# A change to a kernel

A Trainium2 kernel in raw Bass. Each change is traced through the code before it is run; then its result is given, and at the end why.

## The inputs

From the reference program:

~~~python
D_MODEL = 1024
BATCH = 1
SEQ = 256
DEPTH = 2
DEC_BATCH = 8
DEC_SEQ = 4
PAST_LEN = 1024
PAGE_SIZE = 128
HEAD_DIM = 64
N_HEADS = D_MODEL // HEAD_DIM
H_SB = N_HEADS // 2
H_MOBA = N_HEADS - H_SB
MOBA_BLOCK = 256
MOBA_TOPK = 3
NSA_HQ = N_HEADS
NSA_HKV = 4
NSA_GROUP = NSA_HQ // NSA_HKV
CMP_BLOCK = 32
CMP_STRIDE = 16
CMP_HIDDEN = 256
SLC_BLOCK = 64
SLC_TOPK = 16
WINDOW = 512
D_FF = ((8 * D_MODEL + 3 * 256 - 1) // (3 * 256)) * 256
ROPE_THETA = 10000.0
NORM_EPS = 1e-6
SB_QBLOCK = 128
GATHER_QBLOCK = 16
N_EVEN = (DEPTH + 1) // 2
N_ODD = DEPTH // 2
EVEN_IN = 3 * N_HEADS * HEAD_DIM
ODD_IN = NSA_HQ * HEAD_DIM + 6 * NSA_HKV * HEAD_DIM + 3 * NSA_HQ
NEG_BIG = -1e30
FORCE_SCORE = 1e9
kernel_name = 'hybrid_stickbreak_moba_nsa_step'
_drawn_inputs = setup_inputs
def setup_inputs(seed: int = 0) -> dict:
    key = jax.random.key(seed)
    ks = jax.random.split(key, 24)
    n_pages = PAST_LEN // PAGE_SIZE
    n_pool = (5 * DEC_BATCH * n_pages + 3) // 4
    win_eff = min(WINDOW, PAST_LEN)
    f32 = jnp.float32
    def nrm(k, shape, scale=1.0):
        return jax.random.normal(k, shape, f32) * scale
    def gain(k, shape):
        return 1.0 + 0.02 * jax.random.normal(k, shape, f32)
    page_table = jax.random.permutation(ks[0], n_pool)[:DEC_BATCH * n_pages].reshape(DEC_BATCH, n_pages).astype(jnp.int32)
    return {
        'x_prompt': nrm(ks[1], (BATCH, SEQ, D_MODEL)),
        'x_sample': nrm(ks[2], (DEC_BATCH, DEC_SEQ, D_MODEL)),
        'cache_kv0': nrm(ks[3], (N_EVEN, n_pool, PAGE_SIZE, 2, N_HEADS, HEAD_DIM)),
        'cache_kv1': nrm(ks[4], (N_ODD, n_pool, PAGE_SIZE, 4, NSA_HKV, HEAD_DIM)),
        'state_win': nrm(ks[5], (N_ODD, DEC_BATCH, win_eff, 2, NSA_HKV, HEAD_DIM)),
        'page_table': page_table,
        'g_mix0': gain(ks[6], (N_EVEN, D_MODEL)),
        'w_in0': nrm(ks[7], (N_EVEN, D_MODEL, EVEN_IN), D_MODEL ** -0.5),
        'g_q0': gain(ks[8], (N_EVEN, HEAD_DIM)),
        'g_k0': gain(ks[9], (N_EVEN, HEAD_DIM)),
        'w_out0': nrm(ks[10], (N_EVEN, N_HEADS * HEAD_DIM, D_MODEL), (N_HEADS * HEAD_DIM) ** -0.5),
        'g_mix1': gain(ks[11], (N_ODD, D_MODEL)),
        'w_in1': nrm(ks[12], (N_ODD, D_MODEL, ODD_IN), D_MODEL ** -0.5),
        'g_q1': gain(ks[13], (N_ODD, HEAD_DIM)),
        'g_k1': gain(ks[14], (N_ODD, 3, HEAD_DIM)),
        'cmp_pe': nrm(ks[15], (N_ODD, 2, CMP_BLOCK, HEAD_DIM), 0.1),
        'cmp_w1': nrm(ks[16], (N_ODD, 2, CMP_BLOCK * HEAD_DIM, CMP_HIDDEN), (CMP_BLOCK * HEAD_DIM) ** -0.5),
        'cmp_w2': nrm(ks[17], (N_ODD, 2, CMP_HIDDEN, HEAD_DIM), CMP_HIDDEN ** -0.5),
        'w_out1': nrm(ks[18], (N_ODD, NSA_HQ * HEAD_DIM, D_MODEL), (NSA_HQ * HEAD_DIM) ** -0.5),
        'g_ffn': gain(ks[19], (DEPTH, D_MODEL)),
        'w_gu': nrm(ks[20], (DEPTH, D_MODEL, 2 * D_FF), D_MODEL ** -0.5),
        'w_down': nrm(ks[21], (DEPTH, D_FF, D_MODEL), D_FF ** -0.5),
    }
def setup_inputs(seed=0):
    import zlib
    import numpy as np
    out = dict(_drawn_inputs(seed))
    spreads = {}
    factors = {'g_mix0': 2.722,
     'g_q0': 8.0,
     'g_k0': 5.224,
     'g_mix1': 2.819,
     'g_q1': 8.0,
     'g_k1': 4.141,
     'g_ffn': 2.985,
     'cmp_pe': 4.449}
    for name, (base, spread) in spreads.items():
        noise = np.random.default_rng([zlib.crc32(name.encode()), seed]).standard_normal(out[name].shape)
        drawn = base * np.exp(spread * noise) if base else spread * noise
        out[name] = __import__('jax').numpy.asarray(drawn.astype(out[name].dtype))
    for name, factor in factors.items():
        out[name] = (out[name] * factor).astype(out[name].dtype)
    return out
~~~

## The kernel

This version passes the check below. Parts that the changes do not touch are left out, as marked.

~~~python
from contextlib import ExitStack
import concourse.bass as bass
from concourse import mybir
import numpy as np
F32 = mybir.dt.float32
I32 = mybir.dt.int32
ALU = mybir.AluOpType
ACT = mybir.ActivationFunctionType
AX = mybir.AxisListType.X
P = 128
D = 1024
KD = D // P
TP, NB, NQ = 256, 8, 4
TS = NB * NQ
T = TP + TS
PAST, PAGE = 1024, 128
NPG = PAST // PAGE
HD, NH, NKV = 64, 16, 4
DFF = 2816
FT = DFF // P
# ... lines 21 to 23 left out
KVW = NKV * HD
WIN = 512
NWB = WIN // P
NCS = PAST // 16 - 1
NCP = TP // 16 - 1
CH = 256
# ... lines 30 to 50 left out
    half = HD // 2
# ... lines 52 to 75 left out
    at, off = 0, {}
    for name, a in c.items():
        off[name] = (at, a.shape[1])
        at += a.shape[1]
    return np.ascontiguousarray(np.concatenate(list(c.values()), 1).astype(np.float32)), off
def trunk(nc, off, x_prompt, x_sample, cache_kv0, cache_kv1, state_win, page_table, w_in0, w_out0, w_in1, w_out1,
# ... lines 82 to 84 left out
    with ctx:
        def sb(name, cols, dt=F32, rows=P):
            return ctx.enter_context(nc.sbuf_tensor(name, [rows, cols], dt))
        def sem(name):
            return ctx.enter_context(nc.semaphore(name))
        hT = sb("hT", KD * T)[:].rearrange("p (k t) -> p k t", t=T)
        xT = sb("xT", KD * T)[:].rearrange("p (k t) -> p k t", t=T)
        oT = xT
# ... lines 93 to 99 stand in the diff
        big = sb("big", 2 * 8 * 512)
        KT = big[:].rearrange("p (b i n) -> p b i n", b=2, i=8)
# ... lines 102 to 104 left out
        R = sb("rows", 4 * RW)[:].rearrange("p (r n) -> p r n", r=4)
        pq = sb("pq", 2944)
        qb0 = pq[:, 0:2048].rearrange("p (b i c) -> p b i c", b=NB, i=8)
# ... lines 108 to 115 stand in the diff
        vcp = sb("vcp", KVW)
        w2 = sb("w2", 4 * HD)[:].rearrange("p (k h n) -> p k h n", k=2, h=2)
        ct = sb("ct", sum(n for _, n in off.values()))
        gc = sb("gc", 4 * KD)
        gr = sb("gr", 6 * HD)
        pec = sb("pec", 32)
# ... lines 122 to 128 stand in the diff
        gp = sb("gp", NH * 6)[:].rearrange("p (h n) -> p h n", h=NH)
        gs = sb("gs", 12)[:].rearrange("p (g n) -> p g n", g=4)
        st = sb("st", 96)
        osm = sb("osm", 2 * HD)[:].rearrange("p (b n) -> p b n", b=2)
        ps = [ctx.enter_context(nc.psum_tensor(f"ps{i}", [P, 512], F32)) for i in range(8)]
        def C(name, a=0, b=None, rows=P):
            o, n = off[name]
            return ct[0:rows, o + a:o + (n if b is None else b)]
        zero = C("causal", P, P + 1)
        ident = C("ident")
        def rep(ap, axis, n):
            a = ap.unsqueeze(axis)
# ... lines 141 to 147 stand in the diff
        n_ps = [sem(f"meansq{i}") for i in range(4)]
        n_rc = [sem(f"recip{i}") for i in range(4)]
        n_rs = [sem(f"rstd{i}") for i in range(4)]
        n_x = [sem(f"normed{i}") for i in range(4)]
        L2 = range(2)
        in_p, in_e, in_q = ([sem(f"{n}{i}") for i in L2] for n in ("in_done", "in_kept", "in_sample_kept"))
        q_rc, q_rs, q_d = [sem(f"qk_recip{i}") for i in L2], [sem(f"qk_rstd{i}") for i in L2], [sem(f"roped{i}") for i in L2]
        t_p, t_e = [sem(f"qk_turned{i}") for i in L2], [sem(f"qk_kept{i}") for i in L2]
        a_s, a_g, a_m = [sem(f"pscores{i}") for i in L2], sem("psigmoids"), [sem(f"pmax{i}") for i in L2]
        a_e, a_w, a_t = [sem(f"pexp{i}") for i in L2], [sem(f"pweights{i}") for i in L2], [sem(f"pturned{i}") for i in L2]
        a_te, a_pv, a_oe = [sem(f"pkept{i}") for i in L2], [sem(f"pvdone{i}") for i in L2], [sem(f"pokept{i}") for i in L2]
        qb_z, qb_d = [sem(f"qb_zero{i}") for i in L2], [sem(f"qb_ready{i}") for i in L2]
        k_p, k_a, k_d = ([sem(f"{n}{i}") for i in range(3)] for n in ("k_turned", "k_kept_act", "k_kept_dve"))
        k_s, k_n = [sem(f"dscores{i}") for i in L2], [sem(f"dnew{i}") for i in L2]
        r_sg, r_ps = sem("dsigmoids"), [sem(f"scores_read{i}") for i in L2]
        r_m, r_e = [sem(f"dmax{i}") for i in L2], [sem(f"dexp{i}") for i in L2]
        r_w, r_t, r_te = [sem(f"dweights{i}") for i in L2], [sem(f"dturned{i}") for i in L2], [sem(f"dkept{i}") for i in L2]
        v_c, v_x = [sem(f"pv_chunk{i}") for i in L2], [sem(f"heads_picked{i}") for i in L2]
        v_t, v_e = [sem(f"o_turned{i}") for i in L2], [sem(f"o_kept{i}") for i in L2]
        i_m, i_e, i_w, i_p = sem("cmp_max"), sem("cmp_exp"), sem("cmp_probs"), sem("importance")
        i_r = sem("importance_read")
        c_b, c_be, c_h, c_he, c_w, c_we = (sem(n) for n in ("cmp_bias", "cmp_bias_kept", "cmp_hidden", "cmp_silu", "cmp_out", "cmp_kept"))
        p_h, p_he, p_w, p_we = (sem(n) for n in ("pcmp_hidden", "pcmp_silu", "pcmp_out", "pcmp_kept"))
        g_s, g_d, g_l, g_p = sem("gates_done"), sem("gates_stored"), sem("gates_rows"), sem("gates_prompt")
        o_p, o_e = [sem(f"out_done{i}") for i in L2], [sem(f"out_added{i}") for i in L2]
# ... lines 173 to 179 stand in the diff
                 [(0, 0, 8, 2), (1, 512, 8, 2), (2, NQ1, 4, 3), (3, NQ1 + 2 * KVW, 4, 4), (4, NQ1 + 4 * KVW, 4, 5)])
        def full_chunks(l, pos):
# ... lines 182 to 184 left out
        w1_h = cmp_w1[0].rearrange("k (i p) n -> p k i n", p=P)
        plan = []
        def slot_view(s, a, b, **kw):
# ... lines 188 to 209 stand in the diff
            plan.append((("w1", k), p_h, 2 * (k + 1)))
        order = [("k1", 0), ("k1", 1)]
# ... lines 212 to 214 left out
            order += [("v1", 2 * g), ("v1", 2 * g + 1)]
        for kind, b in order:
# ... lines 217 to 223 stand in the diff
            s = i % SLOTS
            fill[s] += 16 * n_dmas(e[0])
            place[e[0]], landed[e[0]] = s, fill[s]
        def take(eng, *name):
            s = place[name]
            eng.wait_ge(s_slot[s], landed[name])
            return ring[:, s, :]
# ... lines 231 to 245 stand in the diff
                                             max_val=cache_kv0.shape[1] - 1), 1)
# ... lines 247 to 257 stand in the diff
                    sp.wait_ge(freed, value)
# ... lines 259 to 295 left out
                for dst, src in jobs:
                    if isinstance(src, tuple):
                        c, b, pg, part = src
                        src = c[page(b, pg), :, part, :].rearrange("g s n -> (g s) n")
                    sp.dma_start(dst, src).then_inc(s_slot[s], 16)
        @block.tensor
        def _(pe):
            mm = nc.tensor.matmul
# ... lines 304 to 310 stand in the diff
                        last = turn(ps[2 * t + j][:, i * P:i * P + WT[t]],
                                    proj[0:WT[t], t, (4 * j + i) * P:(4 * j + i + 1) * P], WT[t])
                    last.then_inc(x_t, 1)
            def mean_rows(i):
                pe.wait_ge(n_sq[i], KD)
# ... lines 316 to 351 left out
            def turn_qk(l, lo, hi):
# ... lines 353 to 357 left out
                for i in range(lo, hi):
# ... lines 359 to 362 left out
                    for j, a in enumerate(cols):
                        last = turn(ps[i % 6][:, j * P:j * P + WT[t]], proj[0:WT[t], t, a:a + P], WT[t])
                    last.then_inc(t_p[l], 1)
# ... lines 366 to 373 stand in the diff
                    mm(ps[h % 2][:, P:3 * P], q[:, P:2 * P], k[:, 0:2 * P], start=True, stop=True).then_inc(a_s[0], 1)
                def turn_w(h):
                    pe.wait_ge(a_w[0], h + 1)
# ... lines 377 to 381 left out
                def values(h):
# ... lines 383 to 387 left out
                    mm(o, proj[:, 0, v:v + HD], pair_first(PTp[:, h % 2, 0:384]), start=True, stop=False)
                    mm(o[:, P:2 * P], proj[:, 1, v:v + HD], PTp[:, h % 2, 256:384], start=False, stop=True).then_inc(a_pv[0], 1)
# ... lines 390 to 399 stand in the diff
                return x[:, 0:256]
            def decode_k0():
                pe.wait_ge(qb_d[0], 1)
                for cc in range(17):
                    if cc < 16:
                        src = take(pe, "k0", cc // 2, cc % 2)
# ... lines 406 to 431 left out
            def turn_o(l, i):
                pe.wait_ge(v_x[l], i + 1)
                if i >= 1:
                    pe.wait_ge(v_e[l], i)
# ... lines 436 to 474 stand in the diff
                    for j in range(4):
# ... lines 476 to 481 left out
            def ffn(l):
# ... lines 483 to 498 left out
                for n in range(8):
                    cg, kh = n // 2, n % 2
                    src = take(pe, "down", l, n)[:, 0:11 * 256].rearrange("p (k n) -> p k n", k=11)
                    if cg >= 2 and kh == 0:
                        pe.wait_ge(d_e[l], 2 * (cg - 1))
                    for j in range(2):
                        for k in range(11):
# ... lines 506 to 564 stand in the diff
                    for hf in range(2):
# ... lines 566 to 570 left out
                hv = hidp.rearrange("p j (h n) -> p j h n", h=NKV)
# ... lines 572 to 580 left out
            def prompt1():
                def scores(h):
                    if h >= 2:
                        pe.wait_ge(a_m[1], h - 1)
                    hb, kv = 64 * (h % 2), h // 4
                    q = qT[hb:hb + 64, h // 2, :]
                    A, B = ps[2 * (h % 2)], ps[2 * (h % 2) + 1]
                    for br, bank in ((0, A), (1, B)):
                        k = kT[hb:hb + 64, 4 * br + kv, :]
                        mm(bank[:, 0:P], q[:, 0:P], k[:, 0:P], start=True, stop=True)
                        mm(bank[:, P:3 * P], q[:, P:2 * P], k[:, 0:2 * P], start=True, stop=True)
                    for t in range(2):
                        last = mm(A[:, 384 + t * NCP:384 + (t + 1) * NCP], q[:, t * P:(t + 1) * P], kcp[hb:hb + 64, kv, :],
                                  start=True, stop=True)
                    last.then_inc(a_s[1], 1)
# ... lines 596 to 606 left out
                def values(h):
# ... lines 608 to 614 left out
                    for br in range(2):
                        v = NQ1 + (3 + 2 * br) * KVW + kv * HD
                        mm(o, proj[:, 0, v:v + HD], X[:, br * 384:br * 384 + 256], start=False, stop=False)
                        last = mm(o[:, P:2 * P], proj[:, 1, v:v + HD], X[:, br * 384 + 256:br * 384 + 384], start=False, stop=br == 1)
                    last.then_inc(a_pv[1], 1)
# ... lines 620 to 629 stand in the diff
                if g >= 1:
                    pe.wait_ge(r_ps[1], g)
                for b2 in range(2):
                    b = 2 * g + b2
                    lo = 64 * b2
# ... lines 635 to 665 left out
            def decode_v1(g):
# ... lines 667 to 684 left out
                for b2 in range(2):
# ... lines 686 to 696 left out
                    mm(o, PT1[0:NCS, 14, lo:lo + 64], vc[0:NCS, b, :], start=False, stop=True).then_inc(v_c[1], 1)
# ... lines 698 to 700 left out
            pe.wait_ge(q_d[0], 6)
# ... lines 702 to 715 stand in the diff
            turn_qk(1, 0, 6)
# ... lines 717 to 742 left out
        def _(act):
            f = nc.scalar.activation
            def copy(out, in_):
                return f(out, in_, ACT.Copy)
# ... lines 747 to 855 left out
            def rows0(g):
                act.wait_ge(k_s[0], 64 * (g + 1))
                act.wait_ge(k_n[0], 4 * (g + 1))
                if g:
                    act.wait_ge(r_t[0], 6 * g)
                for row, s in ((0, SC), (1, -SC)):
                    for j in range(2):
                        f(R[:, row, j * 512:(j + 1) * 512], ps[j][:, :], ACT.Sigmoid, scale=s)
                    last = f(R[:, row, PAST:PAST + TS], ps[4][:, 0:32], ACT.Sigmoid, scale=s)
                last.then_inc(r_sg, 1)
                act.wait_ge(r_m[0], g + 1)
                f(R[:, 3, 0:PAST + TS], R[:, 3, 0:PAST + TS], ACT.Exp, scale=SC, bias=st[:, 40:41],
                  accum_out=st[:, 41:42]).then_inc(r_e[0], 1)
            def keep_o(l, i):
                act.wait_ge(v_t[l], i + 1)
                for b2 in range(2):
                    v = ps[4][0:64, P + 64 * b2:P + 64 * b2 + 64].rearrange("p (i e q) -> p i e q", e=2, q=NQ)
                    c = TP + (2 * i + b2) * NQ
                    for e in range(2):
                        last = copy(oT[e * 64:e * 64 + 64, :, c:c + NQ], v[:, :, e, :])
                last.then_inc(v_e[l], 1)
            def keep_p0(g):
# ... lines 878 to 884 stand in the diff
                        last = copy(PT0[0:TS, y, 8, :], v[0:TS, 0, :])
                    last.then_inc(r_te[0], 1)
            def ffn(l):
                act.wait_ge(n_rc[2 * l + 1], 1)
                f(rst, R[:, 3, T:2 * T], ACT.Sqrt).then_inc(n_rs[2 * l + 1], 1)
                for j in range(FT):
                    a = (j % 2) * T
                    act.wait_ge(u_g[l], j + 1)
# ... lines 893 to 920 stand in the diff
                    W, b = R[:, h % 3, :], 24 * (h % 3)
# ... lines 922 to 962 left out
            def keep_p1(g):
                for i in range(4):
# ... lines 965 to 968 left out
                    else:
# ... lines 970 to 976 stand in the diff
            prompt0()
# ... lines 978 to 993 stand in the diff
                last = f(gates[0:WT[t], t, :], proj[0:WT[t], t, N1 - 48:N1], ACT.Sigmoid)
            last.then_inc(g_s, 1)
            for j in range(4):
                act.wait_ge(p_h, j + 1)
                f(hidp[:, j, :], ps[j][:, 0:NKV * NCP], ACT.Silu, bias=cb[:, j:j + 1]).then_inc(p_he, 1)
# ... lines 999 to 1027 left out
        def _(dve):
            v = nc.vector
            chained = [0]
            def link(ins):
                chained[0] += 1
                ins.then_inc(ch, 1)
                dve.wait_ge(ch, chained[0])
# ... lines 1035 to 1163 left out
            def pick(l, i):
                H = (8, NKV)[l]
                dve.wait_ge(v_c[l], (4 * (i + 1), 2 * (i + 1))[l])
                if i >= 2:
                    dve.wait_ge(v_t[l], i - 1)
                A = R[:, 2, 512:512 + H * HD]
                link(tt(A.rearrange("p (h d) -> p h d", h=H), ps[5][:, 0:H * HD].rearrange("p (h d) -> p h d", h=H),
                        rep(C(f"head{l}"), 2, HD), ALU.mult))
                v.reduce_sum(osm[:, i % 2, :], A.rearrange("p (h d) -> p d h", h=H), AX).then_inc(v_x[l], 1)
# ... lines 1173 to 1176 left out
            def ffn(l):
                norm_cols(2 * l + 1)
                for j in range(FT):
                    a = (j % 2) * T
                    dve.wait_ge(u_p[l], j + 1)
                    if j >= 2:
                        dve.wait_ge(u_a[l], j - 1)
# ... lines 1184 to 1228 stand in the diff
                v.tensor_copy(vcp[0:NCP, :], ps[4][0:NCP, 0:KVW]).then_inc(p_we, 1)
                dve.wait_ge(g_s, 1)
# ... lines 1231 to 1256 left out
                def second(h):
                    W, b, parts = views(h)
                    dve.wait_ge(a_e[1], h + 1)
                    link(v.reciprocal(st[:, b + 18:b + 24], st[:, b + 12:b + 18]))
                    link(tt(st[:, b + 18:b + 24], st[:, b + 18:b + 24], gp[:, h, :], ALU.mult))
                    for x, lo, hi, step in parts:
                        last = tt(x, x, rep(st[:, b + 18 + lo:b + 18 + hi:step], 2, x.shape[2]), ALU.mult)
                    last.then_inc(a_w[1], 1)
# ... lines 1265 to 1291 left out
            def rows1(g):
# ... lines 1293 to 1313 left out
                ts(st[:, 56:58], st[:, 48:50], -SC, None, ALU.mult).then_inc(r_m[1], 1)
                dve.wait_ge(r_e[1], g + 1)
                link(v.reciprocal(st[:, 48:50], st[:, 58:60]))
# ... lines 1317 to 1338 stand in the diff
            dve.wait_ge(g_l, 64)
# ... lines 1340 to 1351 left out
        def _(pool):
# ... lines 1353 to 1387 left out
            for p in range(8):
                for e in range(2):
                    h = 2 * (p % 4) + e
# ... lines 1391 to 1396 stand in the diff
            nc.gpsimd.memset(pq[:, 0:1024], 0.0).then_inc(qb_z[1], 1)
# ... lines 1398 to 1438 left out
def kernel(**inputs):
# ... lines 1440 to 1442 left out
    table, off = constants()
# ... lines 1444 to 1451 left out
    args = [nc.dram_tensor("in_" + n, a.shape, mybir.dt.from_np(a.dtype), kind="ExternalInput").ap() for n, a in arrays.items()]
    args += [nc.dram_tensor(f"out_{i}", s, F32, kind="ExternalOutput").ap() for i, s in enumerate(_OUTS)]
    args.append(nc.dram_tensor("gate_scratch", (NB, NH, NQ, 3), F32, kind="Internal").ap())
# ... lines 1455 to 1457 left out
~~~

## The check

Each version is built for the chip and then run in the instruction-level simulator with its race detector on. The run must end, and the outputs must be finite and agree with the reference within bounds. A version can fail by a data race, a semaphore race, a deadlock, NaN or inf, wrong values, a read of memory that it has not written, or a refusal by the build. The simulator fills memory that was never written with NaN and refuses most reads of bytes that still belong to an earlier tile.

## Change 1, to the kernel above

~~~diff
--- before.py
+++ after.py
@@ -93,7 +93,10 @@
         ring = sb("ring", SLOTS * SLOTW)[:].rearrange("p (s n) -> p s n", s=SLOTS)
         proj_t = sb("proj", 3 * N0)
         proj = proj_t[:].rearrange("p (t n) -> p t n", t=3)
-        w1r = proj_t[:, 0:2 * 16 * CH].rearrange("p (k i n) -> p k i n", k=2, i=16)
+        def w1r(k, i):
+            m = 16 * k + i
+            t, c = (m // 8, m % 8) if m < 24 else ((m - 24) // 4, 8 + m % 4)
+            return proj[:, t, c * CH:(c + 1) * CH]
         qT = sb("qT", KD * T)[:].rearrange("p (k t) -> p k t", t=T)
         kT = sb("kT", KD * T)[:].rearrange("p (k t) -> p k t", t=T)
         x2T, sqT = qT, kT
@@ -108,8 +111,9 @@
         PT0 = pq[:, 0:2304].rearrange("p (y c n) -> p y c n", y=2, c=9)
         qb1 = pq[:, 0:1024].rearrange("p (b i c) -> p b i c", b=NB, i=2)
         PT1 = pq[:, 1024:2944].rearrange("p (j n) -> p j n", j=15)
-        hid = pq[:, 1024:1024 + 4 * 252].rearrange("p (j n) -> p j n", j=4)
-        hidp = pq[:, 1024:1024 + 4 * 60].rearrange("p (j n) -> p j n", j=4)
+        pew = pq[:, 2304:2304 + 2 * CH]
+        hid = pq[:, 2304:2304 + 2 * 252].rearrange("p (j n) -> p j n", j=2)
+        hidp = pq[:, 2304:2304 + 4 * 60].rearrange("p (j n) -> p j n", j=4)
         kc = sb("kc", NB * 2 * NCS)[:].rearrange("p (b i n) -> p b i n", b=NB, i=2)
         vc = sb("vc", NB * KVW)[:].rearrange("p (b n) -> p b n", b=NB)
         kcp = sb("kcp", NKV * NCP)[:].rearrange("p (h n) -> p h n", h=NKV)
@@ -122,7 +126,8 @@
         cb = sb("cb", 4)
         rt = sb("rt", 3)
         rst = R[:, 3, 0:T]
-        smp = sb("smp", 2 * P)[:].rearrange("p (b n) -> p b n", b=2)
+        smp_t = sb("smp", 2 * P)
+        smp = smp_t[:].rearrange("p (b n) -> p b n", b=2)
         pages = sb("pages", NB * NPG, I32, 1)
         ss = sb("ss", 3 * 28)[:].rearrange("p (t n) -> p t n", t=3)
         gates = sb("gates", 3 * 48)[:].rearrange("p (t n) -> p t n", t=3)
@@ -141,7 +146,7 @@
             shape = list(a.shape)
             shape[axis] = n
             return a.broadcast_to(shape)
-        s_page, s_x, s_const, s_kv, s_out, s_w1 = (sem(n) for n in ("s_page", "s_x", "s_const", "s_kv", "s_out", "s_w1"))
+        s_page, s_x, s_first, s_const, s_kv, s_out, s_w1 = (sem(n) for n in ("s_page", "s_x", "s_first", "s_const", "s_kv", "s_out", "s_w1"))
         s_slot = [sem(f"s_slot{i}") for i in range(SLOTS)]
         x_t, x_e, y_t, y_e = sem("x_turned"), sem("x_kept"), sem("y_turned"), sem("y_kept")
         n_sq = [sem(f"squares{i}") for i in range(4)]
@@ -173,7 +178,7 @@
         u_p, u_g, u_u, u_a, u_e = ([sem(f"{n}{i}") for i in L2] for n in ("gu_done", "g_scaled", "u_scaled", "silu_done", "act_kept"))
         c_a = sem("pe_times_w1")
         d_p, d_e = [sem(f"down_done{i}") for i in L2], [sem(f"down_added{i}") for i in L2]
-        ch = sem("vector_chain")
+        ch, pch = sem("vector_chain"), sem("pool_chain")
         nin = [[min(512, n - c) for c in range(0, n, 512)] for n in (N0, N1)]
         IN_ORDER = ([1, 3, 0, 2, 4, 5], [0, 1, 2, 3, 5, 4])
         ROPED = ([(1, 512, 8, 0), (3, 1536, 8, 1)],
@@ -188,22 +193,40 @@
             return ring[:, s, a:b]
         for i, n in enumerate(IN_ORDER[0]):
             plan.append((("in", 0, n), in_p[0], 3 * (i + 1)))
+        plan.insert(1, (("late",), None, 0))
         for cc in range(16):
             plan.append((("k0", cc // 2, cc % 2), k_p[0], 8 * (cc + 1)))
-        for cc in range(16):
-            plan.append((("v0", cc // 2, cc % 2), v_c[0], cc + 1))
+            if cc in (2, 3):
+                plan.append((("w1r", cc - 2), None, 0))
+        steps, nc_steps = [], 0
+        for b in range(NB):
+            if b % 4 == 0:
+                steps.append(("turn", b // 4))
+            for half in range(2):
+                steps.append(("v", b, half))
+                if b >= 1:
+                    for _ in range(4):
+                        steps.append(("c", nc_steps))
+                        nc_steps += 1
+            if b % 2 == 1:
+                steps.append(("pick", b // 2))
+                if b >= 3:
+                    steps.append(("back", b // 2 - 1))
+        steps += [("c", n) for n in range(nc_steps, 8 * (NB + 1))]
+        steps.append(("back", 3))
+        for step in steps:
+            if step[0] == "v":
+                plan.append((("v0", step[1], step[2]), v_c[0], 2 * step[1] + step[2] + 1))
+            elif step[0] == "c" and step[1] % 8 == 0 and step[1] // 8 < NB:
+                plan.append((("cmp", step[1] // 8), k_p[1], step[1] + 8))
         def ffn_plan(l):
             for n in range(2):
                 plan.append((("out", l, n), o_p[l], 4 * (n + 1)))
             for n in range(FT // 2):
                 plan.append((("gu", l, n), u_p[l], 2 * (n + 1)))
-                if l == 0 and n == 4:
-                    plan.append((("w1r",), None, 0))
             for n in range(8):
                 plan.append((("down", l, n), d_p[l], n + 1))
         ffn_plan(0)
-        for b in range(NB):
-            plan.append((("cmp", b), k_p[1], 8 * (b + 1)))
         for i, n in enumerate(IN_ORDER[1]):
             plan.append((("in", 1, n), in_p[1], 3 * (i + 1)))
         for k in range(2):
@@ -217,7 +240,7 @@
             plan.append(((kind, b),) + ((k_p[2], 6 * (b + 1)) if kind == "k1" else (v_c[1], b + 1)))
         ffn_plan(1)
         place, landed, fill = {}, {}, [0] * SLOTS
-        ringed = [e for e in plan if e[0] != ("w1r",)]
+        ringed = [e for e in plan if e[2]]
         def n_dmas(name):
             return {"k0": 4, "v0": 4, "gu": 2, "cmp": NPG, "k1": NPG + 1, "v1": NPG + 1}.get(name[0], 1)
         for i, e in enumerate(ringed):
@@ -231,15 +254,18 @@
         block = ctx.enter_context(nc.Block())
         @block.sync
         def _(sp):
-            sp.dma_start(pages[:], page_table.rearrange("b n -> (b n)").unsqueeze(0)).then_inc(s_page, 16)
-            sp.dma_start(ct[:], consts).then_inc(s_const, 16)
+            n_first = off["group"][0]
+            sp.dma_start(ct[:, 0:n_first], consts[:, 0:n_first]).then_inc(s_first, 16)
             for t in range(2):
                 sp.dma_start(proj[:, t, 0:D], x_prompt[0, t * P:(t + 1) * P, :]).then_inc(s_x, 16)
             sp.dma_start(proj[0:TS, 2, 0:D], x_sample.rearrange("b q d -> (b q) d")).then_inc(s_x, 16)
-            sp.dma_start(gc[:], gcol).then_inc(s_const, 16)
-            sp.dma_start(gr[:], grow).then_inc(s_const, 16)
-            sp.dma_start(pec[:], pecol).then_inc(s_const, 16)
-            sp.dma_start(w2[:, :, :, :], cmp_w2[0].rearrange("k (h p) n -> p k h n", p=P)).then_inc(s_const, 16)
+            sp.dma_start(gc[:], gcol).then_inc(s_first, 16)
+            sp.dma_start(pages[:], page_table.rearrange("b n -> (b n)").unsqueeze(0)).then_inc(s_page, 16)
+            def late_constants():
+                sp.dma_start(ct[:, n_first:], consts[:, n_first:]).then_inc(s_const, 16)
+                sp.dma_start(gr[:], grow).then_inc(s_const, 16)
+                sp.dma_start(pec[:], pecol).then_inc(s_const, 16)
+                sp.dma_start(w2[:, :, :, :], cmp_w2[0].rearrange("k (h p) n -> p k h n", p=P)).then_inc(s_const, 16)
             sp.wait_ge(s_page, 16)
             def page(b, pg):
                 return bass.ds(sp.value_load(pages[0:1, b * NPG + pg:b * NPG + pg + 1], min_val=0,
@@ -247,11 +273,21 @@
             i = 0
             for name, _, _ in plan:
                 kind = name[0]
+                if kind == "late":
+                    late_constants()
+                    continue
                 if kind == "w1r":
-                    sp.wait_ge(o_p[0], 1)
-                    sp.wait_ge(s_kv, 48)
-                    sp.dma_start(w1r[:, 0], w1_h[:, 0]).then_inc(s_w1, 16)
-                    sp.dma_start(w1r[:, 1], w1_h[:, 1]).then_inc(s_w1, 16)
+                    if name[1] == 0:
+                        sp.wait_ge(t_p[0], 12)
+                        sp.wait_ge(s_kv, 48)
+                        for t in range(3):
+                            sp.dma_start(proj[:, t, 0:8 * CH].rearrange("p (i n) -> p i n", n=CH),
+                                         w1_h[:, t // 2, 8 * (t % 2):8 * (t % 2) + 8, :]).then_inc(s_w1, 16)
+                    else:
+                        sp.wait_ge(a_pv[0], NH)
+                        for t in range(2):
+                            sp.dma_start(proj[:, t, 8 * CH:12 * CH].rearrange("p (i n) -> p i n", n=CH),
+                                         w1_h[:, 1, 8 + 4 * t:12 + 4 * t, :]).then_inc(s_w1, 16)
                     continue
                 if i >= SLOTS:
                     _, freed, value = ringed[i - SLOTS]
@@ -304,7 +340,7 @@
             def turn(out, in_, rows=P):
                 return nc.tensor.transpose(out, in_, C("ident", 0, rows, rows))
             pe.wait_ge(s_x, 48)
-            pe.wait_ge(s_const, 80)
+            pe.wait_ge(s_first, 32)
             for t in range(3):
                 for j in range(2):
                     for i in range(4):
@@ -366,8 +402,10 @@
                 pe.wait_ge(t_e[l], hi)
             def prompt0():
                 def scores(h):
-                    if h >= 2:
-                        pe.wait_ge(a_w[0], h - 1)
+                    if h >= 10:
+                        pe.wait_ge(a_m[0], h - 9)
+                    elif h >= 2:
+                        pe.wait_ge(a_g, h - 1)
                     hb = 64 * (h % 2)
                     q, k = qT[hb:hb + 64, h // 2, :], kT[hb:hb + 64, h // 2, :]
                     mm(ps[h % 2][:, 0:P], q[:, 0:P], k[:, 0:P], start=True, stop=True)
@@ -390,10 +428,10 @@
                 scores(0)
                 scores(1)
                 for h in range(NH + 1):
+                    if h + 2 < NH:
+                        scores(h + 2)
                     if h < NH:
                         turn_w(h)
-                    if h + 2 < NH:
-                        scores(h + 2)
                     if h >= 1:
                         values(h - 1)
             def pair_first(x):
@@ -436,39 +474,35 @@
                 if l == 1:
                     pe.wait_ge(i_r, min(i + 3, 4))
                 turn(ps[4][0:64, P:2 * P], osm[:, i % 2, :]).then_inc(v_t[l], 1)
-            def decode_v0(g):
+            def turn_weights0(g):
                 pe.wait_ge(r_w[0], 2 * (g + 1))
                 for i in range(6):
                     y, c0 = i // 3, 4 * (i % 3)
                     n = g * 6 + i
-                    if n >= 2:
-                        pe.wait_ge(r_te[0], n - 1)
+                    if n >= 1:
+                        pe.wait_ge(r_te[0], n)
                     for c in range(c0, min(c0 + 4, 9)):
                         w = P if c < 8 else TS
-                        last = turn(ps[6 + i % 2][0:w, (c - c0) * P:(c - c0 + 1) * P], R[:, 3 * y, c * P:c * P + w])
+                        last = turn(ps[7][0:w, (c - c0) * P:(c - c0 + 1) * P], R[:, 3 * y, c * P:c * P + w])
                     last.then_inc(r_t[0], 1)
                 pe.wait_ge(r_te[0], 6 * (g + 1))
-                for bl in range(4):
-                    b = 4 * g + bl
-                    n = b // 2
-                    if bl % 2 == 0 and n >= 1:
-                        pe.wait_ge(v_x[0], n)
-                    for half in range(2):
-                        src = take(pe, "v0", b, half)
-                        for r in range(4):
-                            c = half * 4 + r
-                            for y in range(2):
-                                lo = (bl % 2) * 64 + y * 32
-                                last = mm(ps[5][lo:lo + 32, :], PT0[:, y, c, 32 * bl:32 * bl + 32],
-                                          src[:, r * D + y * 512:r * D + (y + 1) * 512], start=c == 0, stop=False)
-                        if half == 1:
-                            for y in range(2):
-                                lo = (bl % 2) * 64 + y * 32
-                                last = mm(ps[5][lo:lo + 32, :], PT0[0:TS, y, 8, 32 * bl:32 * bl + 32],
-                                          proj[0:TS, 2, 2 * D + y * 512:2 * D + (y + 1) * 512], start=False, stop=True)
-                        last.then_inc(v_c[0], 1)
-                    if bl % 2 == 1 and n >= 1:
-                        turn_o(0, n - 1)
+            def values0(b, half):
+                bl = b % 4
+                if b % 2 == 0 and half == 0 and b >= 2:
+                    pe.wait_ge(v_x[0], b // 2)
+                src = take(pe, "v0", b, half)
+                for r in range(4):
+                    c = half * 4 + r
+                    for y in range(2):
+                        lo = (bl % 2) * 64 + y * 32
+                        last = mm(ps[5][lo:lo + 32, :], PT0[:, y, c, 32 * bl:32 * bl + 32],
+                                  src[:, r * D + y * 512:r * D + (y + 1) * 512], start=c == 0, stop=False)
+                if half == 1:
+                    for y in range(2):
+                        lo = (bl % 2) * 64 + y * 32
+                        last = mm(ps[5][lo:lo + 32, :], PT0[0:TS, y, 8, 32 * bl:32 * bl + 32],
+                                  proj[0:TS, 2, 2 * D + y * 512:2 * D + (y + 1) * 512], start=False, stop=True)
+                last.then_inc(v_c[0], 1)
             def project_out(l):
                 for n in range(2):
                     src = take(pe, "out", l, n).rearrange("p (k n) -> p k n", k=8)
@@ -506,59 +540,66 @@
                             last = mm(ps[(cg % 2) * 2 + j][:, 0:T], src[:, k, j * P:(j + 1) * P], actT[:, kh * 11 + k, :],
                                       start=kh == 0 and k == 0, stop=kh == 1 and k == 10)
                     last.then_inc(d_p[l], 1)
-            def compress_cache():
-                pe.wait_ge(s_w1, 32)
-                pe.wait_ge(d_e[0], KD)
-                pe.wait_ge(c_a, 1)
-                for j in range(4):
-                    last = mm(ps[4][:, j:j + 1], R[:, 0, j * P:(j + 1) * P], C("mean", 0, 1), start=True, stop=True)
-                last.then_inc(c_b, 1)
-                def second(b):
-                    pe.wait_ge(c_he, 4 * (b + 1))
-                    if b >= 1:
-                        pe.wait_ge(c_we, b)
-                    else:
-                        pe.wait_ge(c_be, 1)
-                    hv = hid.rearrange("p j (h n) -> p j h n", h=NKV)
-                    for par in range(2):
-                        for kp in range(2):
-                            for hf in range(2):
-                                mm(ps[5][par * 64:par * 64 + 64, kp * NCS:(kp + 1) * NCS], w2[:, 0, hf, :], hv[:, hf, 2 * kp + par, :],
-                                   start=hf == 0, stop=hf == 1)
-                    for h in range(NKV):
+            def second_k(b):
+                pe.wait_ge(c_he, 4 * b + 2)
+                if b >= 1:
+                    pe.wait_ge(c_we, 2 * b)
+                for par in range(2):
+                    for kp in range(2):
                         for hf in range(2):
-                            last = mm(ps[4][0:NCS, h * HD:(h + 1) * HD], hv[:, 2 + hf, h, :], w2[:, 1, hf, :],
-                                      start=hf == 0, stop=hf == 1)
-                    last.then_inc(c_w, 1)
-                for bb in range(NB + 1):
-                    if bb < NB:
-                        src = take(pe, "cmp", bb)
-                    if bb >= 1:
+                            h = 2 * kp + par
+                            last = mm(ps[6][par * 64:par * 64 + 64, kp * NCS:(kp + 1) * NCS], w2[:, 0, hf, :],
+                                      hid[:, hf, h * NCS:(h + 1) * NCS], start=hf == 0, stop=hf == 1)
+                last.then_inc(c_w, 1)
+            def second_v(b):
+                pe.wait_ge(c_he, 4 * b + 4)
+                pe.wait_ge(c_we, 2 * b + 1)
+                for h in range(NKV):
+                    for hf in range(2):
+                        last = mm(ps[6][0:NCS, P + h * HD:P + (h + 1) * HD], hid[:, hf, h * NCS:(h + 1) * NCS], w2[:, 1, hf, :],
+                                  start=hf == 0, stop=hf == 1)
+                last.then_inc(c_w, 1)
+            cmp_src = [None]
+            def compress(n):
+                bb, i = n // 8, n % 8
+                if n == 0:
+                    pe.wait_ge(r_ps[0], 2)
+                    pe.wait_ge(r_sg, 2)
+                    pe.wait_ge(c_a, 1)
+                    for j in range(4):
+                        last = mm(ps[0][:, j:j + 1], pew[:, j * P:(j + 1) * P], C("mean", 0, 1), start=True, stop=True)
+                    last.then_inc(c_b, 1)
+                    pe.wait_ge(c_be, 1)
+                if bb < NB:
+                    if i == 0:
+                        cmp_src[0] = take(pe, "cmp", bb)
+                    if n >= 2:
+                        pe.wait_ge((k_a, k_d)[n % 2][1], n // 2)
+                    for r in range(4):
+                        a = (4 * (i % 2) + r) * 512 + (i // 2) * P
+                        last = turn(ps[2 + n % 2][:, r * P:(r + 1) * P], cmp_src[0][:, a:a + P])
+                    last.then_inc(k_p[1], 1)
+                if bb >= 1:
+                    b, j = bb - 1, i // 2
+                    if i == 0:
                         pe.wait_ge(k_a[1], 4 * bb)
                         pe.wait_ge(k_d[1], 4 * bb)
-                    for i in range(8):
-                        if bb < NB:
-                            n = bb * 8 + i
-                            if n >= 2:
-                                pe.wait_ge((k_a, k_d)[n % 2][1], n // 2)
-                            for r in range(4):
-                                a = (4 * (i % 2) + r) * 512 + (i // 2) * P
-                                last = turn(ps[6 + n % 2][:, r * P:(r + 1) * P], src[:, a:a + P])
-                            last.then_inc(k_p[1], 1)
-                        if bb >= 1:
-                            b, j = bb - 1, i // 2
-                            if b >= 1 and i == 1:
-                                second(b - 1)
-                            if i % 2 == 0 and b >= 1:
-                                pe.wait_ge(c_he, 4 * (b - 1) + j + 1)
-                            for o in range(8 * (i % 2), 8 * (i % 2) + 8):
-                                last = mm(ps[j][:, 0:NKV * NCS], w1r[:, j // 2, o, (j % 2) * P:(j % 2 + 1) * P],
-                                          KT[:, b % 2, (j // 2) * 4:(j // 2) * 4 + 4, o:o + 8 * (NCS - 1) + 1:8],
-                                          start=o == 0, stop=o == 15)
-                            if i % 2 == 1:
-                                last.then_inc(c_h, 1)
-                second(NB - 1)
-                pe.wait_ge(c_we, NB)
+                        if b == 0:
+                            pe.wait_ge(s_w1, 80)
+                    if i % 2 == 0 and 4 * b + j >= 2:
+                        pe.wait_ge(c_he, 4 * b + j - 1)
+                    for o in range(8 * (i % 2), 8 * (i % 2) + 8):
+                        last = mm(ps[j % 2][:, 0:NKV * NCS], w1r(j // 2, o)[:, (j % 2) * P:(j % 2 + 1) * P],
+                                  KT[:, b % 2, (j // 2) * 4:(j // 2) * 4 + 4, o:o + 8 * (NCS - 1) + 1:8],
+                                  start=o == 0, stop=o == 15)
+                    if i % 2 == 1:
+                        last.then_inc(c_h, 1)
+                    if i == 4:
+                        second_k(b)
+                    if i == 0 and b >= 1:
+                        second_v(b - 1)
+                    if n == 8 * (NB + 1) - 1:
+                        second_v(b)
             def compress_prompt():
                 for k in range(2):
                     src = take(pe, "w1", k).rearrange("p (i n) -> p i n", i=16)
@@ -620,10 +661,10 @@
                 scores(0)
                 scores(1)
                 for h in range(NH + 1):
+                    if h + 2 < NH:
+                        scores(h + 2)
                     if h < NH:
                         turn_w(h)
-                    if h + 2 < NH:
-                        scores(h + 2)
                     if h >= 1:
                         values(h - 1)
             def decode_k1(g):
@@ -702,14 +743,19 @@
             turn_qk(0, 0, 12)
             prompt0()
             decode_k0()
-            for g in range(2):
-                decode_v0(g)
-            turn_o(0, 3)
+            for step in steps:
+                if step[0] == "turn":
+                    turn_weights0(step[1])
+                elif step[0] == "v":
+                    values0(*step[1:])
+                elif step[0] == "back":
+                    turn_o(0, step[1])
+                elif step[0] == "c":
+                    compress(step[1])
             pe.wait_ge(a_oe[0], 8)
             pe.wait_ge(v_e[0], 4)
             project_out(0)
             ffn(0)
-            compress_cache()
             project_in(1)
             pe.wait_ge(in_e[1], 3 * len(nin[1]))
             pe.wait_ge(q_d[1], 6)
@@ -878,7 +924,7 @@
                 for i in range(6):
                     y, c0 = i // 3, 4 * (i % 3)
                     act.wait_ge(r_t[0], g * 6 + i + 1)
-                    v = ps[6 + i % 2][:, :].rearrange("p (c n) -> p c n", c=4)
+                    v = ps[7][:, :].rearrange("p (c n) -> p c n", c=4)
                     if i % 3 < 2:
                         last = copy(PT0[:, y, c0:c0 + 4, :], v)
                     else:
@@ -893,28 +939,23 @@
                     if j >= 2:
                         act.wait_ge(u_e[l], j - 1)
                     f(R[:, 1, a:a + T], R[:, 0, a:a + T], ACT.Silu).then_inc(u_a[l], 1)
-            def compress_cache():
-                act.wait_ge(c_be, 1)
-                for bb in range(NB + 1):
-                    for i in range(8):
-                        if bb < NB and i % 2 == 0:
-                            act.wait_ge(k_p[1], bb * 8 + i + 1)
-                            if bb >= 2:
-                                act.wait_ge(c_h, 4 * (bb - 1))
-                            keep_pairs(f, copy, bb, i, ps[6]).then_inc(k_a[1], 1)
-                        if bb >= 1 and i % 2 == 1:
-                            b, j = bb - 1, i // 2
-                            act.wait_ge(c_h, 4 * b + j + 1)
-                            if b >= 1:
-                                act.wait_ge(c_w, b)
-                            f(hid[:, j, :], ps[j][:, 0:NKV * NCS], ACT.Silu, bias=cb[:, j:j + 1]).then_inc(c_he, 1)
-            def keep_pairs(f_, cp, bb, i, bank):
-                blk = i // 2
-                for e in range(2):
-                    for par in range(2):
-                        last = cp(KT[par * 64:par * 64 + 64, bb % 2, 2 * blk + e, (i % 2) * 256:(i % 2) * 256 + 256],
-                                  bank[e * 64:e * 64 + 64, par::2])
-                return last
+            def compress(n):
+                bb, i = n // 8, n % 8
+                if bb < NB and i % 2 == 0:
+                    act.wait_ge(k_p[1], n + 1)
+                    if bb >= 2:
+                        act.wait_ge(c_h, 4 * (bb - 1))
+                    for e in range(2):
+                        for par in range(2):
+                            last = copy(KT[par * 64:par * 64 + 64, bb % 2, i + e, 0:256], ps[2][e * 64:e * 64 + 64, par::2])
+                    last.then_inc(k_a[1], 1)
+                if bb >= 1 and i % 2 == 1:
+                    b, j = bb - 1, i // 2
+                    act.wait_ge(c_be, 1)
+                    act.wait_ge(c_h, 4 * b + j + 1)
+                    if j >= 2 or b >= 1:
+                        act.wait_ge(c_w, 2 * b + j // 2)
+                    f(hid[:, j % 2, :], ps[j % 2][:, 0:NKV * NCS], ACT.Silu, bias=cb[:, j:j + 1]).then_inc(c_he, 1)
             def prompt1():
                 def probs(h):
                     act.wait_ge(a_m[1], h + 1)
@@ -970,7 +1011,6 @@
                         copy(PT1[0:TS, 12:14, :], v[0:TS, 0:2, :])
                         last = copy(PT1[0:NCS, 14, :], v[0:NCS, 2, :])
                     last.then_inc(r_te[1], 1)
-            act.wait_ge(s_const, 80)
             squares(0, x_e)
             project_in(0)
             keep_qk(0, 0, 12)
@@ -978,16 +1018,18 @@
             keep_k0(0)
             rows0(0)
             keep_k0(1)
-            keep_p0(0)
-            rows0(1)
-            keep_o(0, 0)
-            keep_p0(1)
-            for i in range(1, 4):
-                keep_o(0, i)
+            for step in steps:
+                if step[0] == "turn":
+                    keep_p0(step[1])
+                    if step[1] == 0:
+                        rows0(1)
+                elif step[0] == "back":
+                    keep_o(0, step[1])
+                elif step[0] == "c":
+                    compress(step[1])
             squares(1, o_e[0])
             ffn(0)
             squares(2, d_e[0])
-            compress_cache()
             project_in(1)
             keep_qk(1, 0, 8)
             for t in range(3):
@@ -1184,45 +1226,32 @@
                         dve.wait_ge(u_e[l], j - 1)
                     tt(R[:, 0, a:a + T], ps[2 * (j % 3)][:, 0:T], rst, ALU.mult).then_inc(u_g[l], 1)
                     tt(R[:, 2, a:a + T], ps[2 * (j % 3) + 1][:, 0:T], rst, ALU.mult).then_inc(u_u[l], 1)
-                if l == 0:
-                    dve.wait_ge(u_a[l], FT)
-                    dve.wait_ge(s_w1, 32)
-                    for i in range(16):
-                        for k in range(2):
-                            acc, w, s_ = R[:, 0, k * CH:(k + 1) * CH], w1r[:, k, i, :], pec[:, k * 16 + i:k * 16 + i + 1]
-                            if i == 0:
-                                last = ts(acc, w, s_, None, ALU.mult)
-                            else:
-                                last = v.scalar_tensor_tensor(acc, w, s_, acc, ALU.mult, ALU.add)
-                        if i < 15:
-                            link(last)
-                    last.then_inc(c_a, 1)
                 for i in range(KD):
                     cg, j = i // 2, i % 2
                     dve.wait_ge(d_p[l], 2 * (cg + 1))
                     tt(hT[:, i, :], hT[:, i, :], ps[(cg % 2) * 2 + j][:, 0:T], ALU.add).then_inc(d_e[l], 1)
-            def compress_cache():
-                dve.wait_ge(c_b, 1)
-                ts(cb[:, :], ps[4][:, 0:4], float(D), None, ALU.mult).then_inc(c_be, 1)
-                def keep_second(b):
-                    dve.wait_ge(c_w, b + 1)
-                    v.tensor_copy(kc[:, b, :, :], ps[5][:, 0:2 * NCS].rearrange("p (i n) -> p i n", i=2))
-                    v.tensor_copy(vc[0:NCS, b, :], ps[4][0:NCS, 0:KVW]).then_inc(c_we, 1)
-                for bb in range(NB + 1):
-                    for i in range(1, 8, 2):
-                        if bb < NB:
-                            dve.wait_ge(k_p[1], bb * 8 + i + 1)
-                            if bb >= 2:
-                                dve.wait_ge(c_h, 4 * (bb - 1))
-                            blk = i // 2
-                            for e in range(2):
-                                for par in range(2):
-                                    last = v.tensor_copy(KT[par * 64:par * 64 + 64, bb % 2, 2 * blk + e, 256:512],
-                                                         ps[7][e * 64:e * 64 + 64, par::2])
-                            last.then_inc(k_d[1], 1)
-                        if bb >= 2 and i == 1:
-                            keep_second(bb - 2)
-                keep_second(NB - 1)
+            def compress(n):
+                bb, i = n // 8, n % 8
+                if n == 0:
+                    dve.wait_ge(c_b, 1)
+                    ts(cb[:, :], ps[0][:, 0:4], float(D), None, ALU.mult).then_inc(c_be, 1)
+                if bb < NB and i % 2 == 1:
+                    dve.wait_ge(k_p[1], n + 1)
+                    if bb >= 2:
+                        dve.wait_ge(c_h, 4 * (bb - 1))
+                    for e in range(2):
+                        for par in range(2):
+                            last = v.tensor_copy(KT[par * 64:par * 64 + 64, bb % 2, i - 1 + e, 256:512],
+                                                 ps[3][e * 64:e * 64 + 64, par::2])
+                    last.then_inc(k_d[1], 1)
+                if i == 5 and bb >= 1:
+                    dve.wait_ge(c_w, 2 * (bb - 1) + 1)
+                    v.tensor_copy(kc[:, bb - 1, :, :], ps[6][:, 0:2 * NCS].rearrange("p (i n) -> p i n", i=2)).then_inc(c_we, 1)
+                last_step = n == 8 * (NB + 1) - 1
+                if (i == 1 and bb >= 2) or last_step:
+                    b = bb - 1 if last_step else bb - 2
+                    dve.wait_ge(c_w, 2 * b + 2)
+                    v.tensor_copy(vc[0:NCS, b, :], ps[6][0:NCS, P:P + KVW]).then_inc(c_we, 1)
             def prompt1():
                 dve.wait_ge(p_w, 1)
                 v.tensor_copy(kcp[:, :, :], ps[5][:, 0:NKV * NCP].rearrange("p (h n) -> p h n", h=NKV))
@@ -1317,22 +1346,25 @@
                 link(tt(st[:, 48:50], st[:, 48:50], gs[:, g, 1:3], ALU.mult))
                 ts(S[:, 0:PAST + TS], S[:, 0:PAST + TS], st[:, 48:49], None, ALU.mult)
                 ts(W[:, 0:WIN + TS], W[:, 0:WIN + TS], st[:, 49:50], None, ALU.mult).then_inc(r_w[1], 1)
-            dve.wait_ge(s_const, 80)
+            dve.wait_ge(s_first, 32)
             dve.wait_ge(x_e, 6)
             for k in range(KD):
                 ts(xT[:, k, :], hT[:, k, :], gc[:, k:k + 1], None, ALU.mult).then_inc(n_x[0], 1)
             norm_rows(0)
+            dve.wait_ge(s_const, 64)
             norm_rope(0)
             prompt0()
             keep_k0(0)
             rows0(0)
             keep_k0(1)
             rows0(1)
-            for i in range(4):
-                pick(0, i)
+            for step in steps:
+                if step[0] == "pick":
+                    pick(0, step[1])
+                elif step[0] == "c":
+                    compress(step[1])
             project_out(0)
             ffn(0)
-            compress_cache()
             norm_rows(2)
             norm_rope(1)
             prompt1()
@@ -1391,6 +1423,21 @@
                     last = nc.gpsimd.tensor_copy(qb0[e * 64:e * 64 + 64, :, p, h * NQ:(h + 1) * NQ],
                                                  qT[e * 64:e * 64 + 64, p, TP:T].rearrange("p (b q) -> p b q", q=NQ))
             last.then_inc(qb_d[0], 1)
+            pool.wait_ge(s_const, 64)
+            pool.wait_ge(s_w1, 80)
+            n_ch = 0
+            for i in range(16):
+                for k in range(2):
+                    acc, e = pew[:, k * CH:(k + 1) * CH], pec[:, k * 16 + i:k * 16 + i + 1]
+                    if i == 0:
+                        nc.gpsimd.tensor_scalar(acc, w1r(k, i), e, None, ALU.mult).then_inc(pch, 1)
+                        n_ch += 1
+                        continue
+                    pool.wait_ge(pch, n_ch)
+                    nc.gpsimd.tensor_scalar(smp_t[:, 0:CH], w1r(k, i), e, None, ALU.mult).then_inc(pch, 1)
+                    pool.wait_ge(pch, n_ch + 1)
+                    nc.gpsimd.tensor_tensor(acc, acc, smp_t[:, 0:CH], ALU.add).then_inc(c_a if (i, k) == (15, 1) else pch, 1)
+                    n_ch += 2
             scale_by_gain(1, x2T, o_e[0])
             gate_up(0)
             scale_by_gain(2, xT, d_e[0])
~~~

### Trace

1. Hunks in order.
- `w1r` becomes a function over `proj`.
- `hid` shrinks to 2 rows at `pq` 2304, `pew` is added there, and `hidp` moves there. `smp_t` is named.
- `s_first` and `pch` are new.
- `plan` and `steps` interleave compression with decode values.
- SP splits the constants into `s_first` (32) and `s_const` (64), and loads w1 in five DMAs.
- `prompt0` and `prompt1` issue `scores(h + 2)` before `turn_w(h)`; the layer-0 score waits become `a_g`/`a_m[0]`.
- Weight turns use only `ps[7]`. Compression uses `ps[0..3]` and `ps[6]`.
- ACT and DVE gain step loops. Pool computes `pew` through `smp_t`.

2. `w1r` indices. m = 16k+i. m=0 is t 0, c 0; m=23 is t 2, c 7; m=24 is t 0, c 8; m=31 is t 1, c 11, ending at column 3072 = N0. The first three DMAs fill `w1_h[:, t // 2, 8 * (t % 2)...]`: t=0 is k0 i0-7, t=1 is k0 i8-15, t=2 is k1 i0-7. The last two give k1 i8-11 and i12-15. All match. Sample V, `proj[0:TS, 2, 2 * D...]`, lies in t 2 columns 2048-3071, which is not overwritten.

3. Are old `proj` bytes still needed? Columns 0-2047 hold q and k. SP waits `t_p[0], 12` (last transpose) and `s_kv, 48` (output DMAs, full counts). Columns 2048-3071 of t 0,1 hold prompt V; SP waits `a_pv[0], NH`, and each `values(h)` increments once on its last matmul, so 16 means all heads. SP has issued k0 pieces 0 to 2 first, and the prompt needs none, so no cycle shows. The issuer of `s_kv` is left out, but the passing code needed those 48 before the FFN loads could go on, while Pool's visible work after `qb_d[0]` waits on `o_e[0]` and `d_e[0]`. An issue behind those would already have stuck, so no such placement on Pool explains a cycle. Closed as far as printed.

4. Layer-1 writes into `proj`. They follow `in_p[1]`, raised by PE after all compression matmuls; the Trainium skill's TensorE page states that matmuls complete in program order. Pool's reads end at `c_a`, which PE waited on. Closed.

5. Pool chain. i=0: two products raise `pch` to 2, `n_ch`=2. i=1,k=0: wait 2, product to 3, wait 3, add to 4. Each later pair adds 2; the last add raises `c_a` instead and nothing waits on `pch` after it. Each read of Pool's own output has a wait. Operands are SBUF fp32, and `smp_t[:, 0:CH]` is exactly 2P=256 columns. `pec` is covered by `s_const, 64` and w1 by `s_w1, 80` = 5×16. `smp` users stand in left-out lines; its name points to sample projection, which precedes `t_p` in layer 0 and follows `c_a` in layer 1.

6. Does `pew` collide in `pq`? It covers 2304-2815; PT0 ends at 2304 and qb0 at 2048. `hid` (2304-2807) overlaps `pew`, but ACT waits `c_be` before its first `hid` write, and `c_be` follows `c_b`, the matmuls reading `pew`. `hidp` and PT1 come after the final second-stage matmul in PE order. The qb1 memset of 0-1023 sits behind Pool's `d_e[0]` work. Closed.

7. Compression banks at entry. n=0 waits `r_ps[0], 2` and `r_sg, 2`, so both groups' scores are read from `ps[0]`, `ps[1]`. Decode-key evacuation precedes those scores. `ps[4]` stays with `turn_o`, `ps[5]` with values, `ps[7]` with weight turns: turn n waits `r_te[0] >= n`, one bank, correct (n=6 waits 6).

8. Turn and KT counts. n=2 waits `k_a[1]` 1, n=3 `k_d[1]` 1, n=8 `k_a[1]` 4. ACT writes `i + e` for even i, DVE `i - 1 + e` for odd i, both equal to 2(i//2)+e. For bb=2, KT half 0 is reused after `c_h` 4, all of block 0. PE at bb, i=0 waits 4bb of each copy. Closed.

9. Hidden and second stage, b=0. j=0 goes to `ps[0]`, j=1 to `ps[1]`, and j=2 waits `c_he` 1. At i=4 `second_k(0)` waits `c_he` 2, produced at ACT i=1,3. ACT j=2 waits `c_w` 1 before overwriting `hid[:,0]`. At bb=2, i=0, `second_v(0)` waits `c_he` 4 and `c_we` 1; DVE copied K at i=5. ACT for b=1 j=0 waits `c_w` 2. `second_k(1)` waits `c_we` 2, from DVE at bb=2, i=1. Last: n=71 calls `second_v(7)`, waiting `c_he` 32 and `c_we` 15; DVE's last step waits `c_w` 16. In `ps[6]`, K and V groups alternate with DVE reads, so no bank conflict and no open accumulation is cleared.

10. Step order. b=2 values wait `v_x` 1; DVE reaches pick 0 after c0-c7, all issued by PE earlier, and `v_c` is 4. pick 2 (b=5) needs `v_t` 1, from back 0 at b=3. Turn 1 needs `r_w` 4 from DVE `rows0(1)`, ahead of all DVE steps; ACT runs `rows0(1)` in its first step. The plan appends `v` and `cmp` in PE's take order, including cmp 7 at tail step 56, freed at `k_p[1]` 64. No cycle.

11. `prompt0` order. Banks alternate by h%2. h=2 waits `a_g` 1, h=9 `a_g` 8 (head 7), h=10 `a_m[0]` 1 (head 8), h=15 6 (head 13). This is right if sigmoids are the only stick-breaking readers of the bank and the maximum step the last MoBA reader; those lines are left out. Does earlier scoring expose a work row that turn order protected? In `prompt1` the row is `h % 3`: scores(h+3) still follows `turn_w(h)`, one iteration earlier, so that closes. Layer 0's row rotation is left out, a residual risk. No wait cycle: the sigmoid or maximum of head h precedes `a_w` h+1.

12. Constants. PE needs `ident` under `s_first`, DVE needs `gc`, and both wait 32. DVE waits 64 before rope; later users follow through `q_d`. ACT's wait is gone, but `squares(0, x_e)` follows PE's `x_t`, hence `s_first`. Whether `mean` and `causal` precede `group` in the table is left out; the split at a named offset supplies no contradiction.

13. Weighing. No fault shows in printed lines. The riskiest new access is the w1 load over live `proj`, closed by `sp.wait_ge(a_pv[0], NH)` and `sp.wait_ge(t_p[0], 12)`. The remaining doubt is a race in left-out `prompt0` readers, then an early constant read. The forecast is a pass.

Verdict before the run: it passes the check (chance of passing: 77 in 100).

### Result

The version failed with a data race.

~~~text
PsumBankConflict: PSUM bank conflict (core 0): PE WRITE(ps6) and the earlier DVE READ(ps6) both use PSUM bank 6, partitions 0-31, and nothing orders them: the earlier instruction is DVE instruction #439 and engine PE is only synchronized with DVE instructions through #438.
Prior Instruction I-13066 : DVE TensorCopy wait:S[cmp_out]>=16 out=[dt.float32@vc_set+1792:[[2048, 63], [1, 256]]] in=[dt.float32@ps6_set+128:[[512, 63], [1, 256]]]  update:S[cmp_kept]++1
Current Instruction I-8030 :  PE Matmult out=[dt.float32@ps6_set:[[512, 128], [1, 288]]] in=[dt.float32@xT_set:[[2304, 128], [1, 288]], dt.float32@ring_set+4352:[[12288, 128], [1, 128]]] start_tensor_calc=True stop_tensor_calc=False tile_size=(128, 128) tile_position=(0, 0) 
~~~

## Trying a fix

The earlier instruction is DVE's last value copy: `ps6` from column 128 into `vc` at 1792 = 7 x 256, after `cmp_out` 16. PE is synchronized through DVE #438, not this #439. In the last step PE calls `second_v(7)`, whose `c_we` wait is 15; DVE then copies and raises `c_we` to 16, which PE never awaits. PE's 288-column write, likely in `project_out(0)`, can overtake that copy. Removing `compress_cache` removed its closing `pe.wait_ge(c_we, NB)`. A repair must wait for all 2 x NB copies before `project_out(0)`, which also orders later `kc` and `vc` reads. The removed opening `pe.wait_ge(d_e[0], KD)` is the same slip: down-projection banks likely need it before `project_in(1)`.

~~~diff
--- before.py
+++ after.py
@@ -755,6 +755,8 @@
             pe.wait_ge(a_oe[0], 8)
             pe.wait_ge(v_e[0], 4)
+            pe.wait_ge(c_we, 2 * NB)
             project_out(0)
             ffn(0)
+            pe.wait_ge(d_e[0], KD)
             project_in(1)
             pe.wait_ge(in_e[1], 3 * len(nin[1]))
~~~

DVE raises `c_we` twice per block, so 16 includes the copy named in the message. Its last `c_w` increment comes from PE before the new wait, so no cycle arises. DVE's eight `d_e[0]` increments need only `d_p[0]`, already issued by PE. Both waits add order alone and no space. The remaining risk is a later layer-1 conflict that this early stop hid, in left-out bank users; a pass is likelier. Chance of passing: 82 in 100.

The patched version passed the check.

The run confirms that both waits together pass; it was not made on a chip. The `c_we` wait cures the reported race. That the reported write stands in `project_out(0)` rests on left-out lines. The `d_e[0]` wait was not tested alone, and its need rests on left-out lines, so that its removal "is the same slip" is not shown. "before `project_out(0)`" is too strict: the wait must precede PE's next `ps6` write, and the end of `compress` would also serve.

## Why change 1 failed

The rule comes from the message and the Trainium skill's PSUM page: a TensorE write and a VectorE read that overlap on one bank and quadrant raise a collision and mostly spoil the read. Before the change, compression came after `project_out(0)` and `ffn(0)`, and its closing wait held PE until the last copy. On the chip the copy can read wrong data when the write overlaps it or lands before it (not run).

The trace in hindsight. Step 9 went wrong: "In `ps[6]`, K and V groups alternate with DVE reads, so no bank conflict". It noted that DVE's last step waits `c_w` 16, but never asked which PE instruction writes the bank next. It had PE's `c_we` 15 and did not notice that PE awaits no higher count.

No step listed the waits of the removed `compress_cache`, though they are printed as removed lines. Eight outputs of 288 fp32 columns, counted by `4 * (n + 1)`, cannot share 512-column banks in pairs. They need all eight banks unless banks are reused, so a later use of bank 6 was to be suspected.

Step 7 checked banks at entry; no step checked them all at exit. Step 13's "No fault shows in printed lines" and its ranking fall with step 9. Its two remaining doubts, `prompt0` readers and an early constant read, were not the fault: the patched version passed with those lines unchanged.

To carry over. When a phase that uses PSUM banks is moved, list each wait removed with its old block and check that the next write to each bank and quadrant is ordered after the last read there, here by PE's wait for `c_we` 16.
